# A change to a kernel

A Trainium2 kernel in raw Bass. Each change is traced through the code before it is run; then its result is given, and at the end why.

## The inputs

From the reference program:

~~~python
D_MODEL = 1024
BATCH = 1
SEQ = 256
DEPTH = 2
HEAD_DIM = 64
ATT_HEADS = D_MODEL // 128
ATT_WIDTH = ATT_HEADS * HEAD_DIM
DILATED_CONFIGS = ((128, 1), (512, 4), (2048, 16))
BLOCK = 128
ROPE_THETA = 10000.0
RWKV_HEAD = 64
RWKV_HEADS = D_MODEL // 128
RWKV_WIDTH = RWKV_HEADS * RWKV_HEAD
DECAY_LORA = 64
AAA_LORA = 64
GATE_LORA = 128
RWKV_COLS = 3 * RWKV_WIDTH + DECAY_LORA + AAA_LORA + GATE_LORA
GMLP_CHUNK = 128
GMLP_GROUPS = 8
GMLP_WIDTH = D_MODEL // 2
GMLP_GROUP_DIM = GMLP_WIDTH // GMLP_GROUPS
N_BRANCH = 3
IN_COLS = 3 * ATT_WIDTH + RWKV_COLS + 2 * GMLP_WIDTH + N_BRANCH * D_MODEL
D_FF = 2816
CONV_WIDTH = 3
RMS_EPS = 1e-6
LN_EPS = 1e-5
GN_EPS = 64e-5
N_HEADS = 8
KV_HEADS = 2
GROUP = N_HEADS // KV_HEADS
Q_DIM = N_HEADS * HEAD_DIM
KV_DIM = KV_HEADS * HEAD_DIM
WINDOW = 128
NUM_BUCKETS = 32
MAX_DISTANCE = 128
CONV_DIM = 512
CONV_WIDTH_2 = 31
N_BRANCHES = 2
GATE_DIM = N_BRANCHES * D_MODEL
PLE_DIM = 256
NEG_INF = -1e9
def setup_inputs(seed=0):
    out = dict(first_inputs(seed))
    for name, value in second_inputs(seed + 1).items():
        if name != "x":
            out[name + "_2"] = value
    return out
def setup_inputs(seed=0):
    import zlib
    import numpy as np
    out = dict(_drawn_inputs(seed))
    spreads = {}
    factors = {'norm_mix': 3.244,
     'rwkv_w_up': 8.0,
     'rwkv_a0': 8.0,
     'rwkv_k_k': 6.893,
     'rwkv_k_a': 5.451,
     'rwkv_gn_w': 8.0,
     'rwkv_gn_b': 8.0,
     'gmlp_ln_g': 8.0,
     'gmlp_ln_b': 8.0,
     'gmlp_b_s': 6.561,
     'ffn_conv_b': 8.0,
     'rel_bias_2': 8.0,
     'norm_ffn1_2': 5.476,
     'norm_mix_2': 6.201,
     'q_norm_2': 8.0,
     'k_norm_2': 8.0,
     'sink_2': 8.0,
     'conv_b_2': 12.279,
     'conv_ln_g_2': 20.535,
     'conv_ln_b_2': 20.197,
     'norm_ffn2_2': 6.141,
     'norm_pe_2': 64.0}
    for name, (base, spread) in spreads.items():
        noise = np.random.default_rng([zlib.crc32(name.encode()), seed]).standard_normal(out[name].shape)
        drawn = base * np.exp(spread * noise) if base else spread * noise
        out[name] = __import__('jax').numpy.asarray(drawn.astype(out[name].dtype))
    for name, factor in factors.items():
        out[name] = (out[name] * factor).astype(out[name].dtype)
    return out
~~~

## The kernel

This version passes the check below. Parts that the changes do not touch are left out, as marked.

~~~python
import math
from contextlib import ExitStack
import numpy as np
import concourse.bass as bass
from concourse import mybir
from concourse.alu_op_type import AluOpType as ALU
ACT = mybir.ActivationFunctionType
AX = mybir.AxisListType
F32 = mybir.dt.float32
F32R = mybir.dt.float32r
S = 256
D = 1024
KD = 8
FF = 2816
KF = 22
L = 2
BT = 8
FIRST = 16
CW, CV = 31, 20
STOP = 9
NT1 = 58 * 8 + 24 * 4 + 64 + 44 * 8 + 22 * 8
NT2 = 2 * (44 * 8 + 22 * 8) + 30 * 8 + 32 + 32 + 64 + 64 + 16
NBLK = L * (NT1 + NT2) // BT
NABLK = L * 48 * 8 // BT
CB = BT * 128
RAW, HL, RAWA = 7, 5, 2
U0 = 16512
KB = 1024
I_RWKV = 1536
I_GMLP = I_RWKV + 1792
I_GATE = I_GMLP + 1024
# ... lines 32 to 37 left out
PARG = [("norm_final", 8), ("c", 8)]
def par_columns():
    at, n = {}, 0
    for l in range(L):
        for name, w in PAR1 + PAR2:
            at[name, l] = (n, w)
            n += w
    for name, w in PARG:
        at[name, 0] = (n, w)
        n += w
    return at, n
PARC, NPAR = par_columns()
CST = [("ident", 128), ("bo", 128), ("bom", 128), ("ones", 128), ("one", 1), ("mhalf", 1), ("eps6", 1), ("eps5", 1),
       ("epsg", 1), ("cos", 256), ("sin", 256),
       ("bias1", 256), ("lvl", 7 * 128), ("mk", 256)]
CSTC = {}
# ... lines 54 to 57 left out
NCST = _n
# ... lines 59 to 102 left out
def group_select():
    g = np.zeros((8, 512), np.float32)
    g[np.arange(512) // 64, np.arange(512)] = 1
    return g
class Engine:
    def __init__(self, sem):
        self.sem, self.n, self.todo, self.seen = sem, 0, [], {}
    def op(self, fn, deps=(), inc=True):
        waits = []
        for sem, v in flat(deps):
            if self.seen.get(id(sem), 0) < v:
                self.seen[id(sem)] = v
                waits.append((sem, v))
        if inc:
            self.n += 1
        self.todo.append((waits, fn, self.sem if inc else None))
        return (self.sem, self.n) if inc else None
    def dma(self, out, in_, sem, deps=()):
        waits = []
        for s, v in flat(deps):
            if self.seen.get(id(s), 0) < v:
                self.seen[id(s)] = v
                waits.append((s, v))
        self.todo.append((waits, lambda e: e.dma_start(out, in_), (sem, 16)))
    def emit(self, e):
        for waits, fn, inc in self.todo:
            for sem, v in waits:
                e.wait_ge(sem, v)
            i = fn(e) if fn else None
            if isinstance(inc, tuple):
                i.then_inc(inc[0], 16)
            elif inc is not None:
                i.then_inc(inc, 1)
def flat(d):
    if d is None:
        return []
    if isinstance(d, tuple) and len(d) == 2 and isinstance(d[1], int):
        return [d]
    return [t for x in d for t in flat(x)]
class Free(list):
    def __init__(self, n):
        super().__init__([None] * n)
        self.held = set()
    def __setitem__(self, n, tok):
        super().__setitem__(n, tok)
        self.held.discard(n)
class Ring:
    def __init__(self, aps, ids=None, free=None):
        self.aps, self.i = aps, -1
        self.ids = ids or list(range(len(aps)))
        self.free = Free(len(aps)) if free is None else free
    def left(self):
        return sum(n not in self.free.held for n in self.ids)
    def get(self):
        for _ in self.aps:
            self.i = (self.i + 1) % len(self.aps)
            n = self.ids[self.i]
            if n not in self.free.held:
                break
        assert n not in self.free.held
        self.free.held.add(n)
        return self.aps[self.i], self.free[n], n
def build(nc, T):
    ctx = ExitStack()
    order, aorder = [], []
    with ctx:
        cur = [U0]
        def place(name, cols, dt=F32, at=None, parts=128):
            if at is None:
                at = cur[0]
                cur[0] += -(-cols * 4 // 32) * 32
            return nc.alloc_sbuf_tensor_at(name, [parts, cols], dt, offset=at)
        def sem(name):
            return ctx.enter_context(nc.semaphore(name))
        PE, V, A, G, SP = (Engine(sem(n)) for n in ("s_pe", "s_dve", "s_act", "s_pool", "s_sp"))
# ... lines 178 to 187 left out
        sml = place("sml", 256)
# ... lines 189 to 193 left out
        NU = (229344 - base) // KB
        assert NU >= 107, NU
        ar = place("arena", NU * 256)
        def un(a, n):
            return ar[:, a * 256:(a + n) * 256]
        def alias(name, a, n, dt=F32R):
            return place(name, n * 256, dt, at=base + a * KB)
        lora, wsT, lnb = un(45, 4), un(53, 4), un(61, 4)
        def C(name):
            a, w = CSTC[name]
            return cst[:, a:a + w]
        def P(name, l=0, j=0, n=1):
            a, w = PARC[name, l]
            return par[:, a + j:a + j + n]
        bank = [ctx.enter_context(nc.psum_tensor(f"bank{i}", [128, 512], F32)) for i in range(8)]
        bfree = Free(8)
        def banks(*ids):
            return Ring([bank[i][:, :] for i in ids], list(ids), bfree)
        mainb, wide = banks(0, 1, 3), banks(0, 1, 4, 5, 6, 7)
# ... lines 213 to 219 left out
        def mm(out, l, r, start, stop, deps=(), inc=False):
            return PE.op(lambda e: e.matmul(out, l, r, start=start, stop=stop, skip_group_check=True), deps, inc)
        def tp(out, in_, deps=(), inc=False):
            n = in_.shape[0]
            return PE.op(lambda e: e.transpose(out, in_, C("ident")[0:n, 0:n]), deps, inc)
        def tt(E, out, a, b, op, deps=()):
            return E.op(lambda e: e.tensor_tensor(out, a, b, op), deps)
        def ts(E, out, a, s1, s2, o0, o1=None, deps=()):
            if o1 is None:
                return E.op(lambda e: e.tensor_scalar(out, a, s1, None, o0), deps)
            return E.op(lambda e: e.tensor_scalar(out, a, s1, s2, o0, o1), deps)
        def stt(out, a, s, b, o0, o1, deps=()):
            return V.op(lambda e: e.scalar_tensor_tensor(out=out, in0=a, scalar=s, in1=b, op0=o0, op1=o1), deps)
        def act(out, in_, f, deps=(), bias=None, scale=1.0, acc=None):
            kw = {}
            if bias is not None:
                kw["bias"] = bias
            if acc is not None:
                kw["accum_out"] = acc
            return A.op(lambda e: e.activation(out, in_, f, scale=scale, **kw), deps)
        def cp(E, out, in_, deps=()):
            if E is A:
                return act(out, in_, ACT.Copy, deps)
            return E.op(lambda e: e.tensor_copy(out, in_), deps)
        def rsq(out, v, deps, eps=None):
            t = act(out, v, ACT.Ln, deps, bias=eps)
            return act(out, out, ACT.Exp, t, scale=-0.5)
        def bc(ap, n, shape):
            return ap.unsqueeze(n).broadcast_to(shape)
        MUL, ADD, SUB, MAX = ALU.mult, ALU.add, ALU.subtract, ALU.max
        sides = []
        def tick():
            for s in reversed(list(sides)):
                if next(s, "end") == "end":
                    sides.remove(s)
        def finish(s):
            if s in sides:
                sides.remove(s)
                for _ in s:
                    pass
        def until(cond):
            while not cond():
                yield
        def room(n):
            return until(lambda: gen.left() >= n)
        st = dict(n=0, slow=False, pause=False, dma=0, split=0, hi_free=[None] * HL, raw_free=[None] * RAW, ready={})
        def load_block():
            b = st["dma"]
            if b >= NBLK:
                return
            r = b % RAW
            SP.dma(raw[r][:, :], T["W"][b], s_raw[r], st["raw_free"][r])
            st["dma"] += 1
        def split_block():
            b = st["split"]
            if b < NBLK:
                ld = (s_raw[b % RAW], 16 * (b // RAW + 1))
                st["ready"][b] = (cp(A, hi[b % HL][:, :], raw[b % RAW][:, :], (ld, st["hi_free"][b % HL])),)
            if 0 < b <= NBLK:
                c = b - 1
                r, t1 = c % RAW, st["ready"][c]
                t2 = tt(V, lo[r][:, :], raw[r][:, :], hi[c % HL][:, :].bitcast(F32), SUB,
                        ((s_raw[r], 16 * (c // RAW + 1)), t1))
                st["ready"][c] = (t1, t2)
            st["split"] += 1
        def tile(key, n=1):
            b, i = divmod(st["n"], BT)
            assert i + n <= BT and len(st["ready"][b]) == 2
            order.extend(key if n > 1 else [key])
            st["n"] += n
            cols = slice(i * 128, (i + n) * 128)
            return hi[b % HL][:, cols], lo[b % RAW][:, cols], st["ready"][b], (b if i + n == BT else None)
        def used(b, tok):
            if b is not None:
                st["hi_free"][b % HL] = tok
                st["raw_free"][b % RAW] = tok
                load_block()
                split_block()
                tick()
        def mm3(out, l, r, first, last, deps, inc):
            (l0, l1), (r0, r1) = l, r
            mm(out, l1, r0, first, False, deps)
            mm(out, l0, r0, False, False)
            return mm(out, l0, r1, False, last, (), inc)
        def proj(out, name, l, m, X, deps, nk=KD, inc=True):
            xh, xl, xt = X
            tok = None
            for k in range(nk):
                wh, wl, wt, b = tile((name, l, k, m))
                last = k == nk - 1
                tok = mm3(out, (wh, wl), (xh(k), xl(k)), k == 0, last, (wt, xt[k], deps if k == 0 else ()),
                          (last and inc) or b is not None)
                used(b, tok)
            return tok
# ... lines 314 to 330 left out
        def load_ada():
            b = aq["dma"]
            if b >= NABLK:
                return
            r = b % RAWA
            SP.dma(rada[r][:, :], T["WA"][b], s_ada[r], aq["free"][r])
            aq["dma"] += 1
# ... lines 338 to 412 left out
        def sq_tile(m, dep):
            t = act(sqb[:, m * 256:(m + 1) * 256], xT[:, m * 256:(m + 1) * 256], ACT.Square, (dep, stat["free"]))
            stat["pend"].append((m, t))
# ... lines 416 to 428 left out
        def rstd(dep=()):
            stat_flush()
            t = act(var_t[:, :], statb[:, 0:256], ACT.Sqrt, (stat["tok"], dep, cst0_t), bias=C("eps6"))
            stat["free"] = bfree[3] = t
            return V.op(lambda e: e.reciprocal(rs_t[:, :], var_t[:, :]), (t, dep))
        hdone = dict(pe=None)
        hview = (lambda k: hh[:, k * 256:(k + 1) * 256], lambda k: hl[:, k * 256:(k + 1) * 256])
        def norm(gain, shift, deps, ext=(), r=None):
            if r is None:
                r = rstd((hdone.get("v"), ext))
# ... lines 439 to 454 left out
        LAST = "no norm follows"
        def scaled(gain, view, war):
            return dict(gain=gain, view=view, war=war, toks=[])
        def x_update(m, ps, scalar, deps, nxt=None):
# ... lines 459 to 472 left out
        def out_proj(name, l, X, scalar, nk, deps=(), nxt=None):
            act(sml[:, 192:193], C("one"), ACT.Sqrt, cst_t)
            for p in range(4):
                ps, free, bi = wide.get()
                for j in range(2):
                    tok = proj(ps[:, j * 256:(j + 1) * 256], name, l, 2 * p + j, X, (free, deps), nk)
                stat_flush()
                for j in range(2):
                    t = x_update(2 * p + j, ps[:, j * 256:(j + 1) * 256], scalar(2 * p + j), (tok, deps), nxt)
                wide.free[bi] = t
            hdone["pe"] = tok
            return tok
        for m in range(8):
            sq_tile(m, x_t)
        def load_small(l, deps):
            SP.dma(lora, T["lora"][l], s_lora, deps)
            SP.dma(wsT, T["wsT"][l], s_lora)
            SP.dma(lnb, T["lnb"][l], s_lora)
            SP.dma(bsel[:, 512:640], T["bs"][l], s_lora)
            if l == 0:
                SP.dma(bsel[:, 0:512], T["gsel"], s_lora)
            return (s_lora, 80 if l == 0 else 80 + 64)
        def cb_(a, n, m):
            return un(a, n).rearrange("p (m t) -> p m t", m=m)
# ... lines 497 to 500 left out
        def views(hi_, lo_):
            return (lambda k: hi_[:, k * 256:(k + 1) * 256], lambda k: lo_[:, k * 256:(k + 1) * 256])
# ... lines 503 to 505 left out
        def now():
            return [(E.sem, E.n) for E in (PE, V, A, G)]
        def rwkv(l, zt, lt, out):
# ... lines 509 to 513 left out
            AR = un(29, 8).rearrange("p (q a t) -> p q a t", a=2, t=128)
# ... lines 515 to 518 left out
            lw, gu = lora[:, 0:512], lora[:, 512:1024]
            t_xw = act(za[0:64, :], za[0:64, :], ACT.Tanh, zt[12])
            t_xg = act(zg, zg, ACT.Tanh, zt[13], scale=0.5)
            t_xg = ts(V, zg, zg, 0.5, 0.5, MUL, ADD, t_xg)
            tk = None
            for m in range(4):
                tk = ts(V, kk[:, m * 256:(m + 1) * 256], k[:, m, :], P("rwkv_k_k", l, m), None, MUL, deps=zt[7])
            yield
            t_sq = act(Lc, kk, ACT.Square, tk)
            yield
            for half in range(2):
# ... lines 530 to 534 left out
                for j in range(2):
                    m = 2 * half + j
                    te = act(ld[:, m * 256:(m + 1) * 256], ps[:, j * 256:(j + 1) * 256], ACT.Exp, (tm, par2_t),
                             bias=negw0[:, 4 * l + m:4 * l + m + 1], scale=-1.0)
                gen.free[bi] = te
                ps, free, bi = gen.get()
                for j in range(2):
                    m = 2 * half + j
                    tm = mm(ps[:, j * 256:(j + 1) * 256], lw[64:128, m * 128:(m + 1) * 128], za[64:128, :], True, True,
                            (zt[12], lt, free), inc=True)
                for j in range(2):
                    m = 2 * half + j
                    ta = act(a_[:, m * 256:(m + 1) * 256], ps[:, j * 256:(j + 1) * 256], ACT.Tanh, (tm, par2_t),
                             bias=halfa0[:, 4 * l + m:4 * l + m + 1], scale=0.5)
                gen.free[bi] = ta
                yield
            for half in range(2):
                ps, free, bi = gen.get()
                tm = mm(ps, C("bo"), Lc[:, half * 512:(half + 1) * 512], True, True, (t_sq, free), inc=True)
                t_n = ts(V, Ev[:, half * 512:(half + 1) * 512], ps, 1e-24, None, MAX, deps=tm)
                gen.free[bi] = t_n
            tmL = tm
            t = ts(V, ld, ld, 1e18, None, ALU.min, deps=te)
            yield
            yield
            t = act(ld, ld, ACT.Ln, t, bias=C("one"))
            t_n = act(Ev, Ev, ACT.Ln, t_n)
            t_ld = act(ld, ld, ACT.Exp, t, bias=C("mhalf"), scale=-1.0)
            t_n = act(Ev, Ev, ACT.Exp, t_n, scale=-0.5)
            t_a = ts(V, a_, a_, 0.5, 0.5, MUL, ADD, ta)
            yield
            for half in range(2):
# ... lines 567 to 584 left out
            mid = q8(Lc)[:, :, 63:64]
            t_r = tt(V, q8(Ep), q8(Lc), mid.broadcast_to([128, 8, 128]), SUB, t_L)
            elm = sml[:, 64:68]
            t_el = act(elm.unsqueeze(2), Lc.rearrange("p (m c t) -> p m c t", m=4, c=2)[:, :, 1, 63:64], ACT.Exp, t_L, scale=-1.0)
            t_v = tt(V, Ev, Ep, ld, SUB, (t_r, t_kk))
            yield
            yield
            t_en = act(En, Ep, ACT.Exp, t_r)
            t_ep = act(Ep, Ep, ACT.Exp, (t_v, t_en), scale=-1.0)
            t_ev = act(Ev, Ev, ACT.Exp, t_v, scale=-1.0)
            send = sml[:, 72:76]
            t_se = tt(V, send, q8(Ep)[:, 0:8:2, 127], elm, MUL, (t_ep, t_el))
            yield
            yield from until(lambda: zt[11] and zt[3])
            t_A = stt(AR[:, :, 0, :], q8(kk), -1.0, q8(Ev), MUL, MUL, (t_ev, t_kk))
            t_b = tt(G, kk, kk, a_, MUL, (t_A, t_a))
            nka = sml[:, 193:197]
            t_nka = ts(V, nka, P("rwkv_k_a", l, 0, 4), -1.0, None, MUL, deps=t_v)
            for m in range(4):
                sl = slice(m * 256, (m + 1) * 256)
                t_f = act(ld[:, sl], a_[:, sl], ACT.Identity, (t_a, t_v, t_nka), bias=nka[:, m:m + 1], scale=P("rwkv_k_a", l, m))
            yield
            t_k2 = stt(kT, ld, 1.0, kT, ADD, MUL, (t_f, tk, zt[7]))
            t_R = tt(G, AR[:, :, 1, :], q8(rT), q8(Ep), MUL, (t_ep, zt[:4]))
            t_K = tt(V, Kn, kT, En, MUL, (t_k2, t_en, zt))
            t_B = tt(V, Bn, kk, En, MUL, (t_b, t_en, zt))
            yield
            yield from until(lambda: "ln_done" in out)
            for m in range(4):
                sl = slice(m * 256, (m + 1) * 256)
                t_q = stt(a_[:, sl], r[:, m, :], P("rwkv_r_k", l, m), k[:, m, :], MUL, MUL, (t_k2, t_b, t_f))
            yield
            for half in range(2):
# ... lines 618 to 623 left out
            t_tok = {}
            for name, src, td in (("B", Bn, t_B), ("K", Kn, t_K), ("V", vT, zt[11])):
                for c in range(2 if name == "V" else 1):
                    ps, free, bi = gen.get()
# ... lines 628 to 637 left out
            NB = un(65, 8).rearrange("p (h t) -> p h t", h=8)
            NK = un(73, 8).rearrange("p (h t) -> p h t", h=8)
# ... lines 640 to 650 left out
            for c in range(2):
# ... lines 652 to 671 left out
                for hg in range(2):
                    hs = slice(4 * hg, 4 * hg + 4)
                    N_ = NB[:, hs, 0:128]
# ... lines 675 to 684 left out
                VT = tok["V"][:, c * 512:(c + 1) * 512]
# ... lines 686 to 762 left out
            for half in range(2):
                sl = slice(half * 512, (half + 1) * 512)
                ps, free, bi = gen.get()
                tm = mm(ps, C("bom"), Yt[:, sl], True, True, (Ytok, free), inc=True)
                t_c = tt(V, yc[:, sl], Yt[:, sl], ps, SUB, (tm, war))
                gen.free[bi] = t_c
            t_s = act(y2, yc, ACT.Square, (t_c, war))
            yield
            for half in range(2):
# ... lines 772 to 775 left out
                gen.free[bi] = t_v2
            t_v2 = act(yv, yv, ACT.Exp, t_v2, scale=-0.5)
            yield
            t_y = [tt(V, yc[:, h], yc[:, h], yv[:, h], MUL, t_v2) for h in (slice(0, 512), slice(512, 1024))]
            yield
            t_y1 = [act(y2[:, m * 256:(m + 1) * 256], yc[:, m * 256:(m + 1) * 256], ACT.Identity, (t_y[m // 2], tm),
                        bias=P("rwkv_gn_b", l, m), scale=P("rwkv_gn_w", l, m)) for m in range(4)]
            t_y3 = []
            for h in range(2):
# ... lines 785 to 788 left out
        def attention1(l, qt, vt, out):
# ... lines 790 to 793 left out
            PT = un(14, 6).rearrange("p (h s) -> p h s", h=4)
            nm, rs = sml[:, 80:96], sml[:, 96:112]
            war_s, war_p = out["swap_free"], ()
            for hg in range(2):
# ... lines 798 to 800 left out
                for j in range(4):
# ... lines 802 to 804 left out
                    tm = mm(ps[:, j * 128:(j + 1) * 128], q, k, True, True, (qt, free), inc=(j == 3))
                t0 = stt(S0b, ps.rearrange("p (h s) -> p h s", h=4), 0.125, bc(C("bias1")[:, 128:256], 1, [128, 4, 128]), MUL, ADD,
                         (tm, war_s))
                gen.free[bi] = t0
                for pp in range(2):
                    ps, free, bi = gen.get()
                    for j in range(2):
# ... lines 812 to 814 left out
                        tm = mm(ps[:, j * 256:(j + 1) * 256], q, k, True, True, (qt, free), inc=(j == 1))
                    t1 = stt(S1b[:, 2 * pp:2 * pp + 2, :], ps.rearrange("p (h s) -> p h s", h=2), 0.125,
                             bc(C("bias1"), 1, [128, 2, 256]), MUL, ADD, (tm, war_s))
                    gen.free[bi] = t1
# ... lines 819 to 855 left out
                for pp in range(2):
# ... lines 857 to 864 left out
                    a = cp(A, ysh[po:po + 64, sl], ps[po:po + 64, :], (tm, yfree))
                    v = tt(V, ysl[po:po + 64, sl], ps[po:po + 64, :], ysh[po:po + 64, sl].bitcast(F32), SUB, (a, yfree))
                    gen.free[bi] = (a, v)
                    out["y", hg, pp] = (a, v)
                war_p = tm
                yield
        def need_ada(l, g):
            st["pause"] = False
            while (l, g) not in modt:
                next(modulation)
            return modt[l, g]
        def branch_item(l, n, m, X, Y):
            ps, free, bi = mainb.get()
            hlast = proj(ps[:, 0:256], "w_in", l, ("c", I_GATE + n * D + m * 128), X, free)
            tok = proj(ps[:, 256:512], ("w_branch", n), l, ("c", m * 128), Y, (), nk=4)
            th, tfree, ti = thr.get()
            a = act(th, ps[:, 0:256], ACT.Tanh, (tok, tfree), scale=0.5)
            mg = merged[:, m * 256:(m + 1) * 256]
            t = stt(th, th, 1.0, ps[:, 256:512], ADD, MUL, a)
            mainb.free[bi] = thr.free[ti] = t
            mg_t[m] = thr.free[ti] = tt(V, mg, mg, th, ADD, (t, mg_t[m]))
            return tok, hlast
        thr = Ring([rs_t[:, :], var_t[:, :]])
        merged = un(97, 8)
        mg_t = [None] * 8
        mg_free = [None]
        def merge_split(m, deps, view, toks):
            mg = merged[:, m * 256:(m + 1) * 256]
            a = cp(A, view[0](m), mg, (mg_t[m], deps))
            v = tt(V, view[1](m), mg, view[0](m).bitcast(F32), SUB, (a, deps))
            toks.append((a, v))
        def block1(l, nxt=None):
            if l == 0:
                stat_flush()
            need_ada(l, 0)
            need_ada(l, 1)
            r = rstd() if l == 0 else None
            st["slow"] = False
            dep0 = now()
            if l == 0:
                split_block()
                split_block()
            lt = load_small(l, dep0)
            w3 = wsT.rearrange("p (g i) -> p g i", g=8)
            tw = tt(G, w3, w3, bc(C("mk")[:, 128:256], 1, [128, 8, 128]), MUL, (lt, cst_t))
            gsc = sml[:, 112:120]
            t = stt(gsc, mod[:, l * 48 + 8:l * 48 + 16], 1.0, P("norm_mix", l, 0, 8), ADD, MUL, (modt[l, 1], par_t))
            X = norm(lambda k: gsc[:, k:k + 1], lambda k: mod[:, l * 48 + k:l * 48 + k + 1], (t, modt[l, 0]), dep0, r)
            if l == 0:
                for _ in range(HL - 2):
                    split_block()
            slots = [ar[:, 37 * 256 + i * 514:37 * 256 + (i + 1) * 514].rearrange("p (m t) -> p m t", m=2) for i in range(3)]
            shift = Ring(slots)
            z = cb_(15, 14, 14)
            zt = [None] * 14
            mz = [G.op(lambda e, sl=sl: e.memset(sl[:, :, 0:1], 0.0), dep0) for sl in slots]
            ro, ao = {}, {}
            rw = rwkv(l, zt, lt, ro)
            zc = lambda p: [("w_in", ("c", I_RWKV + (2 * p + j) * 128)) for j in range(2)]
            early = [mainb.get() for _ in range(2)]
            done = proj_many([(ps, free, zc(p)) for p, (ps, free, _) in zip((6, 2), early)], l, X)
            for p in (6, 2, 3, 0, 1, 4, 5):
                if early:
                    (ps, _, bi), tok = early.pop(0), done.pop(0)
                else:
                    ps, free, bi = mainb.get()
                    for j in range(2):
                        tok = proj(ps[:, j * 256:(j + 1) * 256], "w_in", l, ("c", I_RWKV + (2 * p + j) * 128), X, free)
                m = 2 * p
                Pt, pf, pi = shift.get()
                a = act(Pt[:, :, 1:257], ps.rearrange("p (m t) -> p m t", m=2), ACT.Copy, (tok, pf, dep0))
                mainb.free[bi] = a
                t = tt(V, z[:, m:m + 2, :], Pt[:, :, 0:256], Pt[:, :, 1:257], SUB, (a, mz, dep0))
                for j in range(2):
                    zt[m + j] = stt(z[:, m + j, :], z[:, m + j, :], P("rwkv_mu", l, m + j), Pt[:, j, 1:257], MUL, ADD, t)
                shift.free[pi] = zt[m + 1]
                if p == 3:
                    sides.append(rw)
                    st["pause"] = l == 1
            if l == 0:
                bias2_table()
            u, vtk = un(89, 4), un(93, 4)
            tv = proj_tok(l, I_GMLP + 512, X, vtk, ACT.Gelu_apprx_tanh, (dep0, X[2]))
            st6, mv = sml[:, 120:132], sml[:, 132:136]
            def token_norm():
                for c in range(2):
                    b6, ag = st6[:, 6 * c:6 * c + 6], mv[:, 2 * c:2 * c + 2]
                    vv = vtk[:, c * 512:(c + 1) * 512]
                    t = V.op(lambda e, b6=b6, vv=vv: e.bn_stats(b6, vv), tv[c])
                    t = V.op(lambda e, b6=b6, ag=ag: e.bn_aggr(ag, b6), t)
                yield
                var = mv[:, 1:4:2]
                t = act(var, var, ACT.Sqrt, t, bias=C("eps5"))
                yield
                t = V.op(lambda e: e.reciprocal(var, var), t)
                tn = []
                for c in range(2):
                    vv, ag = vtk[:, c * 512:(c + 1) * 512], mv[:, 2 * c:2 * c + 2]
                    tc = ts(V, vv, vv, ag[:, 0:1], ag[:, 1:2], SUB, MUL, t)
                    tc = tt(G, vv, vv, lnb[:, 0:512], MUL, (tc, lt))
                    tn.append(tt(G, vv, vv, lnb[:, 512:1024], ADD, tc))
                ro["ln_done"] = tn
            sides.append(token_norm())
            tu = []
            for p in range(2):
                ps, free, bi = mainb.get()
                for j in range(2):
                    tok = proj(ps[:, j * 256:(j + 1) * 256], "w_in", l, ("c", I_GMLP + (2 * p + j) * 128), X, free)
                tu.append(act(u[:, p * 512:(p + 1) * 512], ps, ACT.Gelu_apprx_tanh, (tok, dep0, X[2])))
                mainb.free[bi] = tu[-1]
            mg_free[0] = (dep0, now() if l == 0 else ())
            def gates(n, p, dst, deps):
                ps, free, bi = mainb.get()
                for j in range(2):
                    tok = proj(ps[:, j * 256:(j + 1) * 256], "w_in", l, ("c", I_GATE + n * D + (2 * p + j) * 128), X, free)
                mainb.free[bi] = t = act(dst[:, p * 512:(p + 1) * 512], ps, ACT.Tanh, (tok, deps), scale=0.5)
                return t, tok
            g2t = [gates(2, 0, merged, mg_free[0])[0]]
            while "ln_done" not in ro:
                tick()
            tn = ro["ln_done"]
# ... lines 986 to 998 left out
            a = cp(A, ysh[:, :], u, (t, dep0))
            v = tt(V, ysl[:, :], u, ysh[:, :].bitcast(F32), SUB, (a, dep0))
            ro["gmlp"] = (a, v, tok)
            Y = (ysX[0], ysX[1], [(a, v)] * 4)
# ... lines 1003 to 1009 left out
            for p in range(4):
                ps, free, bi = mainb.get()
                for j in range(2):
                    tok = proj(ps[:, j * 256:(j + 1) * 256], "w_in", l, ("c", (2 * p + j) * 128), X, free)
# ... lines 1014 to 1019 left out
                v1 = cp(V, sq_[96:128, :], ps[64:96, :], dd)
                mainb.free[bi] = (a0, a1, v1)
                t = tt(V, q2(rawq), q2(rawq), bc(C("cos"), 1, [128, 2, 256]), MUL, a0)
                g = tt(G, q2(sq_), q2(sq_), bc(C("sin"), 1, [128, 2, 256]), MUL, (a1, v1))
                t = tt(V, rawq, rawq, sq_, ADD, (t, g))
                qt.append(t)
                if p % 2:
                    swfree = t
            vt = proj_tok(l, 1024, X, un(20, 4), ACT.Copy, pd)
            ao["swap_free"] = qt
            at = attention1(l, qt, vt, ao)
# ... lines 1031 to 1033 left out
            for p in range(4):
                ps, free, bi = mainb.get()
                for j in range(2):
                    tb = proj(ps[:, j * 256:(j + 1) * 256], ("w_branch", 2), l, ("c", (2 * p + j) * 128), Y, free, nk=4)
                mg = merged[:, p * 512:(p + 1) * 512]
                t = stt(mg, mg, 1.0, ps, ADD, MUL, (tb, g2t[p]))
                mainb.free[bi] = mg_t[2 * p] = mg_t[2 * p + 1] = t
            ao["ys_tok"] = tb
            while "qk_free" not in ao:
# ... lines 1043 to 1048 left out
            Y = (ysX[0], ysX[1], [(ao["y", 0, m // 2], ao["y", 1, m // 2]) for m in range(4)])
# ... lines 1050 to 1054 left out
            for k in range(4):
                sl = slice(k * 256, (k + 1) * 256)
                a = cp(A, ysh[:, sl], y[:, sl], (ty[k // 2], tb))
                toks.append((a, tt(V, ysl[:, sl], y[:, sl], ysh[:, sl].bitcast(F32), SUB, (a, tb))))
            Y = (ysX[0], ysX[1], toks)
            toks = []
            for p in range(4):
# ... lines 1062 to 1064 left out
                g, mg = gr[:, p * 512:(p + 1) * 512], merged[:, p * 512:(p + 1) * 512]
                t = stt(g, g, 1.0, ps, ADD, MUL, (tok, grt[p]))
                wide.free[bi] = t
                mg_t[2 * p] = mg_t[2 * p + 1] = tt(V, mg, mg, g, ADD, (t, mg_t[2 * p], mg_t[2 * p + 1]))
# ... lines 1069 to 1072 left out
            M = (hview[0], hview[1], toks)
            need_ada(l, 2)
            ghalf = sml[:, 136:144]
            t = ts(V, ghalf, mod[:, l * 48 + 16:l * 48 + 24], 0.5, None, MUL, deps=modt[l, 2])
            out_proj("w_out", l, M, lambda m: ghalf[:, m:m + 1], 8, t)
            for g in (3, 4, 5):
                need_ada(l, g)
            dep0 = now()
            t = stt(gsc, mod[:, l * 48 + 32:l * 48 + 40], 1.0, P("norm_ffn", l, 0, 8), ADD, MUL, (modt[l, 4], dep0))
            X = norm(lambda k: gsc[:, k:k + 1], lambda k: mod[:, l * 48 + 24 + k:l * 48 + 25 + k], (t, modt[l, 3]), dep0)
            pads = Ring([ar[:, 97 * 256 + i * 258:97 * 256 + (i + 1) * 258] for i in range(3)])
            tmps = Ring([un(101 + i, 1) for i in range(4)])
            mz = [G.op(lambda e, p=p: e.memset(p[:, 0:2], 0.0), dep0) for p in pads.aps]
            ft = []
            st["slow"] = True
            stage1 = stage2 = None
            def product(m, tm_, ti, ps, bi, t, tok):
                a = act(tm_, tm_, ACT.Gelu_apprx_tanh, t)
                t = tt(V, tm_, tm_, ps[:, 256:512], MUL, (a, tok))
                bfree[bi] = t
                return (m, tm_, ti, t)
            def halves(m, tm_, ti, t):
                hs = slice(m * 256, (m + 1) * 256)
                a = cp(A, acth[:, hs], tm_, (t, dep0))
                v = tt(V, actl[:, hs], tm_, acth[:, hs].bitcast(F32), SUB, (a, dep0))
                tmps.free[ti] = (v, a)
                ft.append((a, v))
# ... lines 1100 to 1102 left out
            for m in range(KF + 2):
# ... lines 1104 to 1113 left out
                if m < KF:
                    pd_, pf, pi = pads.get()
                    a = cp(A, pd_[:, 2:258], ps[:, 0:256], (tok, pf, mz, dep0))
                    tm_, tf, ti = tmps.get()
                    w = lambda j: P("ffn_conv_w", l, j * KF + m)
                    t = ts(V, tm_, pd_[:, 2:258], w(2), P("ffn_conv_b", l, m), MUL, ADD, (a, tf, dep0))
                    t = stt(tm_, pd_[:, 1:257], w(1), tm_, MUL, ADD, (t, mz))
                    t = stt(tm_, pd_[:, 0:256], w(0), tm_, MUL, ADD, t)
                    pads.free[pi] = t
                    stage1 = (m, tm_, ti, ps, bi, t, tok)
                if l == L - 1 and m == 2:
# ... lines 1125 to 1127 left out
            F = (lambda k: acth[:, k * 256:(k + 1) * 256], lambda k: actl[:, k * 256:(k + 1) * 256], ft)
# ... lines 1129 to 1132 left out
        def proj_tok(l, col, X, dst, f, deps, name="w_in"):
            b2 = [mainb.get() for _ in range(2)]
            for k in range(8):
                wh, wl, wt, b = tile([(name, l, k, ("c", col + 128 * i)) for i in range(4)], 4)
# ... lines 1137 to 1142 left out
            for t_ in range(2):
                a = act(dst[:, t_ * 512:(t_ + 1) * 512], b2[t_][0], f, (tok, deps))
                mainb.free[b2[t_][2]] = a
                out.append(a)
            return out
# ... lines 1148 to 1150 left out
        def bias2_table():
            oh, rb, vm, fb = un(97, 2), un(99, 1), un(100, 2), un(102, 2)
            ps, free, bi = gen.get()
            t = mm(ps[0:8, :], rb[0:32, 0:8], oh[0:32, :], True, True, ((s_b2, 48), free), inc=True)
            t = tt(V, fb[0:8, :], ps[0:8, :], vm[0:8, :], ADD, (t, (s_b2, 48)))
            gen.free[bi] = t
            SP.dma(T["scr"], fb[0:8, :], s_sc, t)
            return t
        def bias2_load(dep):
            SP.dma(un(61, 1)[:, 0:128], T["flip"], s_hk, (dep, (s_sc, 16)))
            for t_ in range(2):
                SP.dma(hank[:, :, t_, :], T["hank"][t_], s_hk, dep)
            b2["dep"] = dep
        def bias2_head(h):
            ps, free = adab, aq["bank"]
            t = mm(ps, un(61, 1)[:, 0:128], hank[:, h, :, :].rearrange("p T s -> p (T s)"), True, True,
                   ((s_hk, 48), free), inc=True)
            t = cp(A, bias2[:, h, :, :].rearrange("p T s -> p (T s)"), ps, (t, b2["dep"]))
            aq["bank"] = t
            b2["t"] = t
        def swiglu(l, wi, wo, X, gain, view, war=(), rs=None, mid=None):
            dep0 = now()
            tmps = Ring([un(97 + 2 * i, 2) for i in range(4)])
            two = lambda ap: ap.rearrange("p (j t) -> p j t", j=2)
            ft = []
            stage1 = stage2 = None
            def product(m, tm_, ti, a):
                return (m, tm_, ti, tt(V, tm_[:, 0:256], tm_[:, 0:256], tm_[:, 256:512], MUL, a))
            def halves(m, tm_, ti, t):
                hs = slice(m * 256, (m + 1) * 256)
                a = cp(A, acth[:, hs], tm_[:, 0:256], (t, dep0))
                v = tt(V, actl[:, hs], tm_[:, 0:256], acth[:, hs].bitcast(F32), SUB, (a, dep0))
                tmps.free[ti] = (v, a)
                ft.append((a, v))
# ... lines 1185 to 1208 left out
            F = (lambda k: acth[:, k * 256:(k + 1) * 256], lambda k: actl[:, k * 256:(k + 1) * 256], ft)
# ... lines 1210 to 1212 left out
        def attention2(l, q, kT, Vt, qt, vt, out):
            S_ = un(28, 8).rearrange("p (s T k) -> p s T k", s=4, T=2)
            PT = un(36, 8).rearrange("p (s a t) -> p s a t", s=4, a=2)
            mx, nm, rs, es = sml[:, 144:152], sml[:, 152:160], sml[:, 160:168], sml[:, 168:176]
            v4 = lambda ap: ap.rearrange("p (m T) -> p m T", m=4)
            war_s = war_p = out["dep"]
            for g in range(2):
                for s in range(4):
# ... lines 1221 to 1223 left out
                    for t_ in range(2):
                        tm = mm(ps[:, t_ * 256:(t_ + 1) * 256], q[po:po + 64, m * 256 + t_ * 128:m * 256 + t_ * 128 + 128],
                                kT[po:po + 64, :], True, True, (qt, free), inc=(t_ == 1))
                    ts_ = stt(S_[:, s, :, :], ps.rearrange("p (T k) -> p T k", T=2), 0.125, bias2[:, m + 4 * f, :, :],
                              MUL, ADD, (tm, b2["t"], war_s))
                    gen.free[bi] = ts_
# ... lines 1230 to 1232 left out
                t = tt(V, v4(mx), v4(mx), sk, MAX, t)
                t = ts(V, nm, mx, -1.0, None, MUL, deps=t)
                t2 = tt(V, v4(es), v4(nm), sk, ADD, t)
                yield
# ... lines 1237 to 1257 left out
                for pp in range(2):
# ... lines 1259 to 1265 left out
                    a = cp(A, ysh[po:po + 64, sl], ps[po:po + 64, :], (tm, out["dep"]))
                    v = tt(V, ysl[po:po + 64, sl], ps[po:po + 64, :], ysh[po:po + 64, sl].bitcast(F32), SUB, (a, out["dep"]))
                    gen.free[bi] = (a, v)
                    out["y", g, pp] = (a, v)
                war_p = tm
                yield
        def conv2(l, Cb, ct, out):
            acc, yc, y2 = un(16, 4), un(20, 4), un(24, 4)
            q4 = lambda ap: ap.rearrange("p (m t) -> p m t", m=4)
            tl = [None] * 4
            diag = Ring([un(62, 2)[:, i * 128:(i + 1) * 128] for i in range(4)])
            w = lambda m, j: P("conv_w_2", l, j * 4 + m)
            for pair in (0, 2):
                pc, pfree, pi = gen.get()
                todo = [(m, j) for m in (pair, pair + 1) for j in range(CV, CW)]
                built = []
                def build_diag():
                    m, j = todo.pop(0)
                    dg, df, di = diag.get()
                    built.append((m, j, dg, di, act(dg, C("ident"), ACT.Identity, (df, cst_t, out["dep"]), scale=w(m, j))))
                def tap():
                    m, j, dg, di, t = built.pop(0)
                    diag.free[di] = mm(pc[:, (m - pair) * 256:(m - pair + 1) * 256], dg, Cb[:, m, j:j + 256], j == CV, j == CW - 1,
                                       (t, ct[m], pfree), inc=True)
                    return diag.free[di]
                for j in range(0, CV, 2):
                    for j_ in range(j, min(j + 2, CV)):
                        for m in (pair, pair + 1):
                            o = acc[:, m * 256:(m + 1) * 256]
                            if j_ == 0:
                                tl[m] = ts(V, o, Cb[:, m, 0:256], w(m, 0), P("conv_b_2", l, m), MUL, ADD, (ct[m], out["dep"]))
                            else:
                                tl[m] = stt(o, Cb[:, m, j_:j_ + 256], w(m, j_), o, MUL, ADD, tl[m])
                    while built:
                        tp_ = tap()
# ... lines 1301 to 1309 left out
                o = acc[:, pair * 256:(pair + 2) * 256]
                tl[pair] = tl[pair + 1] = gen.free[pi] = tt(V, o, o, pc, ADD, (tp_, tl[pair], tl[pair + 1]))
            yield
            ps, free, bi = gen.get()
            for m in range(4):
                tm = mm(ps[:, 0:256], C("ones"), acc[:, m * 256:(m + 1) * 256], m == 0, m == 3, (tl[m], free), inc=(m == 3))
            t = stt(q4(yc), bc(ps[:, 0:256], 1, [128, 4, 256]), -2.0, q4(acc), MUL, ADD, (tm, out["dep"]))
            gen.free[bi] = t
            yield
# ... lines 1319 to 1323 left out
            vr = acc[:, 0:256]
            t = act(vr, ps[:, 0:256], ACT.Ln, (tm, t), bias=C("eps5"), scale=2.0)
            gen.free[bi] = t
            t = act(vr, vr, ACT.Exp, t, scale=-0.5)
            yield
            t = tt(V, q4(yc), q4(yc), bc(vr, 1, [128, 4, 256]), MUL, t)
            yield
            t2 = [act(y2[:, m * 256:(m + 1) * 256], yc[:, m * 256:(m + 1) * 256], ACT.Silu, (t, tm),
                      bias=P("conv_ln_b_2", l, m), scale=P("conv_ln_g_2", l, m)) for m in range(4)]
            out["y"] = (y2, t2)
        def mixer2(l, X, gain):
            dep0 = now()
            two = lambda ap: ap.rearrange("p (j t) -> p j t", j=2)
            gated = Ring([un(89, 2), un(91, 2)])
            qr, sq = un(0, 5), un(6, 5)
            Vt = un(5, 1)
            Cb = ar[:, 11 * 256:11 * 256 + 4 * 286].rearrange("p (m t) -> p m t", m=4)
            gA, gC = un(73, 8), un(89, 8)
            mz = G.op(lambda e: e.memset(Cb, 0.0), dep0)
            ct = []
            ao, co = dict(dep=dep0), dict(dep=dep0)
            cv = conv2(l, Cb, ct, co)
            def gate(m, th, ti, t):
                a = act(th[:, 0:256], th[:, 0:256], ACT.Tanh, t)
                t = stt(Cb[:, m, 15:271], th[:, 0:256], 1.0, th[:, 256:512], ADD, MUL, (a, mz))
                gated.free[ti] = t
                ct.append(t)
                if m == 1:
                    sides.append(cv)
            for m in range(4):
                ps, free, bi = mainb.get()
                proj(ps[:, 0:256], "w_in_2", l, ("c", 1280 + m * 128), X, free, inc=False)
                tok = proj(ps[:, 256:512], "w_in_2", l, ("c", 768 + m * 128), X, ())
                if m == 0:
                    r = rstd(dep0)
                    r2 = ts(V, var_t[:, :], rs_t[:, :], 0.5, None, MUL, deps=r)
                th, tf, ti = gated.get()
                t = tt(V, two(th), two(ps), bc(var_t[:, :], 1, [128, 2, 256]), MUL, (tok, tf, r2, dep0))
                mainb.free[bi] = t
                if m:
                    gate(*late)
                late = (m, th, ti, t)
            gate(*late)
            for t_ in range(2):
                tok = mm(adab[:, t_:t_ + 1], rs_t[0:1, t_ * 128:(t_ + 1) * 128], C("one")[0:1, 0:1], True, True,
                         (r, aq["bank"], cst_t), inc=True)
            rcol = sml[:, 176:178]
            t_rc = aq["bank"] = cp(A, rcol, adab[:, 0:2], (tok, dep0))
            tq = []
# ... lines 1373 to 1423 left out
            Y = (ysX[0], ysX[1], [(ao["y", 0, m // 2], ao["y", 1, m // 2]) for m in range(4)])
# ... lines 1425 to 1441 left out
            Y = (ysX[0], ysX[1], toks)
# ... lines 1443 to 1457 left out
            M = (mview[0], mview[1], toks)
# ... lines 1459 to 1461 left out
        def ple_load(l):
            dep0 = now()
            pf = un(62, 2)
            SP.dma(pf, T["p"][l], s_p, dep0)
            pt = (s_p, 16 * (l + 1))
            def split(m):
                if m == KF:
                    a = cp(A, ysh[:, 0:512], pf, (pt, dep0))
                    v = tt(V, ysl[:, 0:512], pf, ysh[:, 0:512].bitcast(F32), SUB, (pt, a, dep0))
                    split.tok = (a, v)
            return split
        def ple(l, X, p_t, nxt):
            dep0 = now()
            Y = (ysX[0], ysX[1], [p_t] * 2)
# ... lines 1476 to 1506 left out
                def mid(m):
                    if m <= 8:
                        k = m - 1
                        x = xT[:, k * 256:(k + 1) * 256]
                        stt(x, x, gain(k), rs_t[:, :], MUL, MUL, (r1, dep))
# ... lines 1512 to 1514 left out
        def second_half(nxt):
            X = (hview[0], hview[1], nxt["toks"])
            for l in range(L):
                fin = rstd_final(lambda k: P("norm_final", 0, k)) if l == 0 else None
                X = swiglu(l, "w_ffn1_in_2", "w_ffn1_out_2", X, lambda k: P("norm_mix_2", l, k), hview, (), fin,
                           (lambda m: fin.mid(m)) if fin else None)
                X = mixer2(l, X, lambda k: P("norm_ffn2_2", l, k))
                split = ple_load(l)
                X = swiglu(l, "w_ffn2_in_2", "w_ffn2_out_2", X, lambda k: P("norm_pe_2", l, k), pview, now(), None, split)
                nxt = scaled(lambda k: P("norm_ffn1_2", l + 1, k), hview, now()) if l < L - 1 else LAST
                ple(l, X, split.tok, nxt)
                if l < L - 1:
                    X = (hview[0], hview[1], nxt["toks"])
# ... lines 1528 to 1549 left out
            def _(e):
                SP.emit(e)
            @block.tensor
            def _(e):
                PE.emit(e)
            @block.vector
            def _(e):
                V.emit(e)
            @block.scalar
            def _(e):
                A.emit(e)
            @block.gpsimd
            def _(e):
                G.emit(e)
# ... lines 1564 to 1593 left out
def features_first(x):
    n = x.shape[1] // 128
    return np.ascontiguousarray(np.asarray(x).T.reshape(n, 128, x.shape[0]).transpose(1, 0, 2).reshape(128, -1))
def program(nc):
    def din(name, shape):
        return nc.dram_tensor(name, list(shape), F32, kind="ExternalInput").ap()
    T = dict(W=din("W", (NBLK, 128, CB)), WA=din("WA", (NABLK, 128, CB)), par=din("par", (128, NPAR)),
# ... lines 1601 to 1604 left out
    T["out"] = nc.dram_tensor("out", [128, 2048], F32, kind="ExternalOutput").ap()
    scr = nc.dram_tensor("scr", [8, 512], F32, kind="Internal").ap()
# ... lines 1607 to 1609 left out
def kernel(**inputs):
# ... lines 1611 to 1620 left out
    arrays = dict(
        W=stream(inputs, order, NBLK), WA=stream(inputs, aorder, NABLK), par=packed_parameters(inputs),
# ... lines 1623 to 1630 left out
~~~

## The check

Each version is built for the chip and then run in the instruction-level simulator with its race detector on. The run must end, and the outputs must be finite and agree with the reference within bounds. A version can fail by a data race, a semaphore race, a deadlock, NaN or inf, wrong values, a read of memory that it has not written, or a refusal by the build. The simulator fills memory that was never written with NaN and refuses most reads of bytes that still belong to an earlier tile.

## Change 1, to the kernel above

~~~diff
--- before.py
+++ after.py
@@ -913,11 +913,10 @@
             if l == 0:
                 for _ in range(HL - 2):
                     split_block()
-            slots = [ar[:, 37 * 256 + i * 514:37 * 256 + (i + 1) * 514].rearrange("p (m t) -> p m t", m=2) for i in range(3)]
-            shift = Ring(slots)
             z = cb_(15, 14, 14)
             zt = [None] * 14
-            mz = [G.op(lambda e, sl=sl: e.memset(sl[:, :, 0:1], 0.0), dep0) for sl in slots]
+            omu = sml[:, 208:222]
+            t_mu = ts(V, omu, P("rwkv_mu", l, 0, 14), -1.0, 1.0, MUL, ADD, dep0)
             ro, ao = {}, {}
             rw = rwkv(l, zt, lt, ro)
             zc = lambda p: [("w_in", ("c", I_RWKV + (2 * p + j) * 128)) for j in range(2)]
@@ -931,13 +930,12 @@
                     for j in range(2):
                         tok = proj(ps[:, j * 256:(j + 1) * 256], "w_in", l, ("c", I_RWKV + (2 * p + j) * 128), X, free)
                 m = 2 * p
-                Pt, pf, pi = shift.get()
-                a = act(Pt[:, :, 1:257], ps.rearrange("p (m t) -> p m t", m=2), ACT.Copy, (tok, pf, dep0))
-                mainb.free[bi] = a
-                t = tt(V, z[:, m:m + 2, :], Pt[:, :, 0:256], Pt[:, :, 1:257], SUB, (a, mz, dep0))
+                a = [act(z[:, m + j, :], ps[:, j * 256:(j + 1) * 256], ACT.Identity, (tok, t_mu, dep0),
+                         scale=omu[:, m + j:m + j + 1]) for j in range(2)]
                 for j in range(2):
-                    zt[m + j] = stt(z[:, m + j, :], z[:, m + j, :], P("rwkv_mu", l, m + j), Pt[:, j, 1:257], MUL, ADD, t)
-                shift.free[pi] = zt[m + 1]
+                    zt[m + j] = stt(z[:, m + j, 1:256], ps[:, j * 256:j * 256 + 255], P("rwkv_mu", l, m + j), z[:, m + j, 1:256],
+                                    MUL, ADD, (a, tok, dep0))
+                mainb.free[bi] = zt[m + 1]
                 if p == 3:
                     sides.append(rw)
                     st["pause"] = l == 1
~~~

### Trace

1. Inventory.
- Hunk 1 removes the three 514-column slots in the arena from unit 37, the `shift` ring and the three Pool memsets `mz`. It adds `omu = sml[:, 208:222]`, written on the Vector queue from `P("rwkv_mu", l, 0, 14)`, with token `t_mu`.
- Hunk 2 removes the PSUM-to-slot copy, the subtraction and the slot release. It adds two Identity activations per pair into `z[:, m+j, :]`, scaled by an `omu` column. Each `stt` now reads `ps[:, j*256:j*256+255]` and updates `z[:, m+j, 1:256]`. The release of `mainb.free[bi]` moves from the ScalarE token to `zt[m + 1]`.

2. Arithmetic. The old form is z = mu*(prev - cur) + cur, with prev = 0 at token 0 from the memset column. The new form writes (1-mu)*cur everywhere and then adds mu*prev for tokens 1..255. At token 0 both give (1-mu)*cur. At token 1 the `stt` reads PSUM column j*256, which is cur[0]. At token 255 it reads j*256+254, which is cur[254]. For j=1 the range is 256..510 and it does not cross into j=0. The two forms differ only in fp32 rounding.

3. The constant. `ts(V, omu, P(...), -1.0, 1.0, MUL, ADD, dep0)` matches `ts(E, out, a, s1, s2, o0, o1, deps)`, so omu = 1 - mu. `RWKV_COLS` is 1792 = 14*128, and the pairs p = 0..6 address columns 0..13. Thus `l, 0, 14` spans the same 14 columns that the `stt` reads one at a time, and `omu` is 14 wide. For p=6, `m + j` is 12 and 13, the last two columns of `omu`.

4. Is mu in SBUF when `t_mu` reads it? The read now comes before the projections. The old first read of mu waited on `(a, mz, dep0)` and named no parameter load. On the same Vector queue, before `t_mu`, the `gsc` instruction waits `(modt[l, 1], par_t)`, and `emit` places that wait ahead of everything later on the queue. `par_t` therefore covers `t_mu` if it covers these columns. `par2_t` guards `negw0` and `halfa0` in `rwkv`. Its definition and the parameter load are left out. If mu belonged to a later load, the old read would have needed an ordering through another Vector wait between the two places, and the printed waits there are on weight blocks, ScalarE and Pool. This stays a small residual, with nothing printed against it.

5. Is `sml` 208..221 free? `sml` has 256 columns. Printed uses are 64:68, 72:76, 80:96, 96:112, 112:120, 120:136, 136:144, 144:176, 176:178, 192:193 and 193:197, and none reaches 208. The live range runs from `t_mu` to the activations of p=5, while `rw` runs as a side from p=3 on. Some `rwkv` lines are left out, so a hidden use of 208+ cannot be excluded, but none is shown. In layer 1, rewriting `omu` waits `dep0 = now()`, which includes the ScalarE count covering every layer-0 read.

6. `t_mu` to the activations. Each activation waits `(tok, t_mu, dep0)`, so ScalarE waits on the Vector semaphore at that count before it reads the [128,1] scale. Can this wait close a cycle? `t_mu` waits only on counts from before the norm. Nothing ScalarE issues later is needed by it, so no cycle exists.

7. Legality. The output is fp32 SBUF, the input is fp32 PSUM, and the scale is a per-partition SBUF pointer, which the Trainium skill's ScalarE page allows as a `[128,1]` operand. Identity without a bias and with a pointer scale also occurs in `build_diag`: `act(dg, C("ident"), ACT.Identity, ..., scale=w(m, j))`. The `stt` has one tensor input in PSUM (`ps`) and one in SBUF (`z`). The PSUM page limits a VectorE instruction to one PSUM tensor input, and this meets it. Starting `z` at element 1 is 4-byte aligned for fp32. Output and in1 are the same bytes element for element, and one input in PSUM rules out the 2-port mode.

8. PSUM bank conflict between ScalarE and VectorE. Both engines now read one bank, and the PSUM page says even read against read collides. Take p=6. Activation j=0 reads columns 0:256 and activation j=1 reads 256:512. Does `stt` j=0 start while activation j=1 still reads? Its deps are `(a, tok, dep0)`, where `a` is the list of both tokens, and `flat` expands it. VectorE waits for the higher ScalarE count before the first `stt`, so the accesses are apart. The same line separates them for the middle trip p=0 and the last, p=5.

9. Against TensorE. `tok` is the final projection of the pair, so all writes to the bank precede the reads. The next writer waits on `mainb.free[bi] = zt[m + 1]`, the second `stt`. Reaching that Vector count requires both `stt` instructions, and these waited for both activations. The ScalarE reads are thus ordered before the new matmul through VectorE, even though the release no longer names ScalarE.

10. Ring trips. `early` holds two of banks 0, 1 and 3. Trips p=6 and p=2 pop them and each assigns `mainb.free[bi]`. Trip p=3 is the first to call `mainb.get()`. No `get` lies between an activation and the moved release, so `Free.held` is cleared in time and the assertion holds. The early `tok` values come from `proj_many`, whose body is partly left out but unchanged.

11. Completeness of `zt`. Does a consumer waiting on `zt[m+j]` see token 0, which only ScalarE writes? The `stt` behind that token waited for `a`, so the ScalarE write is ordered before it. For example, `act(za[0:64, :], ..., zt[12])` waits on VectorE, which waited on ScalarE. All 256 columns are covered. The read of `z[..., 1:256]` by the `stt` is ordered after its write by the same `a`.

12. Earlier owners of `z`. Units 15..28 are now first written by ScalarE, with `dep0` and `tok`. Earlier users are covered by `dep0`, and the norm that ran after it is behind `tok` through X. The pairs write disjoint columns of `z`, so a side already reading k or v is untouched.

13. Removed waits. `mz` also made VectorE wait for Pool, whose earlier instruction after `dep0` was `tw`. Did anything lean on that? `tw` writes `wsT`, and its token is named for its consumer in lines left out. No printed Vector instruction touches `wsT`. The slots at units 37..43 have no remaining printed reader, and the later FFN `mz` is newly assigned before its use. Removing the memsets leaves no unwritten column, since activations fill all 256.

14. Weighing. The riskiest new access is the shared reading of one PSUM bank by ScalarE and VectorE, closed by `(a, tok, dep0)` with both activation tokens. The bank's reuse is closed by `mainb.free[bi] = zt[m + 1]`. What remains is unseen: columns 208..221 in hidden lines, and the parameter load covering mu. Neither shows a fault, so the forecast is a pass.

Verdict before the run: it passes the check (chance of passing: 89 in 100).

### Result

The version passed the check.

## Why change 1 passed

A near version failed with a data race:

~~~text
PsumBankConflict: PSUM bank conflict (core 0): DVE READ(bank0) and the earlier Activation READ(bank0) both use PSUM bank 0, partitions 0-31, and nothing orders them: the earlier instruction is Activation instruction #30 and engine DVE is only synchronized with Activation instructions through #29.
Prior Instruction I-25993 : ACT Activation out=[dt.float32@arena_81_set+7168:[[27648, 128], [1, 256]]] in=[dt.float32@bank0_set+256:[[512, 128], [1, 256]], 0, dt.float32@sml_76_set+221:[[256, 128], [1, 1]], 0] func=ActivationFunctionType.Identity  update:S[s_act]++1
[cut]
~~~

From that version to this one:

~~~diff
--- before.py
+++ after.py
@@ -935,5 +935,5 @@
                 for j in range(2):
                     zt[m + j] = stt(z[:, m + j, 1:256], ps[:, j * 256:j * 256 + 255], P("rwkv_mu", l, m + j), z[:, m + j, 1:256],
-                                    MUL, ADD, (a[j], tok, dep0))
+                                    MUL, ADD, (a, tok, dep0))
                 mainb.free[bi] = zt[m + 1]
                 if p == 3:
~~~

The change makes two engines read one PSUM bank. For a pair, ScalarE runs two Identity activations on `ps`, and VectorE then runs two `stt` reads of the same `ps`. The break would come easily at the first `stt`: its data needs only the j=0 activation, while the j=1 activation may still be reading columns 256:512 of that bank. `(a, tok, dep0)` carries both activation tokens, `flat` expands the list, and `emit` makes VectorE wait for both before the first `stt`.

The near version had `(a[j], tok, dep0)`. Its message names ScalarE #30 reading `bank0_set+256` with scale `sml_76_set+221`, while VectorE was synchronized only through #29. Column 221 is 208+13, and `arena_81_set+7168` is unit 28, which is 15+13. That is p=6, j=1, so the racing read is the j=0 `stt`. The named partitions are 0-31.

The rule is that two engines must not use one bank and quadrant at once, reads included. The message and the Trainium skill's PSUM page both state it. Reuse of the bank is ordered by `mainb.free[bi] = zt[m + 1]`, reached only after both activations and both `stt` instructions. Behaviour on a chip was not run.

The trace in hindsight. The forecast was right. Step 8 decided it: it asked whether `stt` j=0 could start while activation j=1 still reads, and closed the question with the list `a`, the exact element the near version lacks. Step 4 is slightly false where it says "The old first read of mu waited on `(a, mz, dep0)`": that tuple belonged to the subtraction, and the `stt` that read mu waited on `t`. Steps 4 and 5 rest on left-out lines for the parameter load and for hidden uses of `sml` 208..221; the pass shows the check found no fault there. Step 10 leans on `proj_many` and step 13 on lines of `norm` and on the hidden consumer of `tw`.

To carry over. When a change lets VectorE read a PSUM bank that ScalarE also reads, check that the first VectorE read waits for the last ScalarE read of that bank, not only for the activation that feeds its own columns.
